# A change to a kernel

A Trainium2 kernel in raw Bass. Each change is traced through the code before it is run; then its result is given, and at the end why.

## The inputs

From the reference program:

~~~python
D_MODEL = 1024
BATCH = 1
SEQ = 512
DEPTH = 1
D_POOL = D_MODEL
POOL_GROUPS = 4
POOL_GROUP_DIM = D_POOL // POOL_GROUPS
POOL_WINDOWS = (2, 4, 8, 16)
D_MLSTM = D_MODEL
MLSTM_HEADS = 4
HEAD_DIM = D_MLSTM // MLSTM_HEADS
N_DIRS = 2
CONV_WIDTH = 5
CHUNK = 128
N_BRANCHES = 2
EPS = 1e-6
NEG_INIT = -1e30
SPLIT_SIZES = (D_POOL, D_POOL, D_MLSTM, D_MLSTM, D_MLSTM, D_MLSTM, D_MLSTM,
               2 * N_DIRS * MLSTM_HEADS, D_MODEL, D_MODEL)
D_IN = 2 * D_POOL + 5 * D_MLSTM + 2 * N_DIRS * MLSTM_HEADS + N_BRANCHES * D_MODEL
DEPTH_2 = 2
HEAD_DIM_2 = 64
A_Q_HEADS = 6
A_KV_HEADS = 2
WINDOW = 128
B_HEADS = 6
MOBA_BLOCK = 256
MOBA_TOPK = 3
MOBA_Q_CHUNK = 64
C_HEADS = 12
FOX_Q_BLOCK = 128
MEM_HEADS = 4
MEM_LEN = 256
EVEN_MIX = (A_Q_HEADS + B_HEADS + MEM_HEADS) * HEAD_DIM_2
ODD_MIX = (C_HEADS + MEM_HEADS) * HEAD_DIM_2
EVEN_IN = sum(EVEN_SPLIT)
ODD_IN = sum(ODD_SPLIT)
N_ALIBI = A_Q_HEADS + B_HEADS
NEG = -1e30
SCALE = HEAD_DIM_2 ** -0.5
def setup_inputs(seed=0):
    out = dict(first_inputs(seed))
    for name, value in second_inputs(seed + 1).items():
        if name != "x":
            out[name + "_2"] = value
    return out
def setup_inputs(seed=0):
    import zlib
    import numpy as np
    out = dict(_drawn_inputs(seed))
    spreads = {}
    factors = {'conv_qk_b': 8.0,
     'b_igate': 8.0,
     'e_norm_2': 8.0,
     'e_qk_norm_2': 8.0,
     'e_sinks_2': 5.937,
     'e_mem_norm_2': 8.0,
     'o_norm_2': 8.0,
     'o_qk_norm_2': 8.0,
     'o_mem_norm_2': 8.0}
    for name, (base, spread) in spreads.items():
        noise = np.random.default_rng([zlib.crc32(name.encode()), seed]).standard_normal(out[name].shape)
        drawn = base * np.exp(spread * noise) if base else spread * noise
        out[name] = __import__('jax').numpy.asarray(drawn.astype(out[name].dtype))
    for name, factor in factors.items():
        out[name] = (out[name] * factor).astype(out[name].dtype)
    return out
~~~

## The kernel

This version passes the check below. Parts that the changes do not touch are left out, as marked.

~~~python
from collections import namedtuple
from contextlib import ExitStack
import numpy as np
import concourse.bass as bass
from concourse import mybir
F32 = mybir.dt.float32
F32R = mybir.dt.float32r
ACT = mybir.ActivationFunctionType
ALU = mybir.AluOpType
AX = mybir.AxisListType
P = 128
D = 1024
KT = D // P
S = 512
TT = S // P
UC = 256
SLOT = KT * UC
SLOTS = 3
EPS = 1e-6
BIG = 1e30
FLOOR = -3e38
HEADS, HD = 4, 256
WINDOWS = (2, 4, 8, 16)
TAPS = 5
# ... lines 25 to 31 stand in the diff
WIN = 128
MEM = 256
MT = MEM // P
A_HEADS, B_HEADS, C_HEADS, M_HEADS = 6, 6, 12, 4
SLOPES = [2.0 ** (-8.0 * (h + 1) / (A_HEADS + B_HEADS)) for h in range(A_HEADS + B_HEADS)]
_widths = [("pre_g", KT), ("conv_w", 16 * TAPS), ("conv_b", 16), ("pool_scale", KT), ("mlstm_g", KT),
# ... lines 38 to 40 left out
VC = {}
# ... lines 42 to 50 left out
Job = namedtuple("Job", "t k0 keys q k bias v sink slot")
# ... lines 52 to 65 left out
def edge_constants():
    out = []
    for w in WINDOWS:
        for t0 in (0, S - PAD):
            for t in range(t0, t0 + PAD):
                lo, hi = max(t - w // 2, 0), min(t + w - 1 - w // 2, S - 1)
# ... lines 72 to 82 left out
        self.eng, self.sem, self.n = eng, sem, 0
# ... lines 84 to 87 left out
def hybrid_block_then_two_attention_layers(nc, A, vecs_d, consts_d, out):
    stack = ExitStack()
    with stack:
        base = (nc.sbuf_base + 63) // 64 * 64
        K = 1024
        def at(name, shape, offset, dt=F32):
            return nc.alloc_sbuf_tensor_at(name, shape, dt, offset=base + offset)
        def sem(name):
            return stack.enter_context(nc.semaphore(name))
        HT, OP, RAW, WHI, R0, R1, R2, R3, R4, CST = (
            0, 32 * K, 64 * K, 88 * K, 112 * K, 128 * K, 144 * K, 160 * K, 177 * K, 193 * K)
        ht_hi = at("ht_hi", [P, KT, S], HT, F32R)
        ht_lo = at("ht_lo", [P, KT, S], HT + 16 * K, F32R)
        op_hi = at("op_hi", [P, KT, S], OP, F32R)
        op_lo = at("op_lo", [P, KT, S], OP + 16 * K, F32R)
# ... lines 103 to 107 left out
        vecs = at("vecs", [P, NVEC], CST + K)
        masks1 = at("masks1", [P, 2, S], CST + 2 * K)
        masks2 = at("masks2", [P, S + P + 2 * WIN], CST + 2 * K)
        causal_r = at("causal_r", [P, P], R3 + 16 * K, F32R)
        ident_r = at("ident_r", [P, P], CST + 6 * K + 512, F32R)
        bones_r = at("bones_r", [P, P], R3 + 16 * K + 512, F32R)
        rowmax = at("rowmax", [64, S], CST + 11 * K)
        csum = at("csum", [C_HEADS, S], CST + 7 * K)
        mkT = at("mkT", [P, 2, MEM], CST + 9 * K)
        mv = at("mv", [P, MT, MEM], CST + 11 * K)
        stats = at("stats", [P, 6, 64], CST + 13 * K)
        gcol = at("gcol", [P, TT, 2, HEADS], CST + 14 * K + 512)
        floorc = at("floorc", [P, TT, 2, HEADS], CST + 14 * K + 640)
        small = at("small", [P, 24], CST + 14 * K + 768)
        xrow = at("xrow", [P, TT, D], R4)
        xnrow = at("xnrow", [P, TT, D], R0)
        rowmax_all = at("rowmax_all", [P, 2, S], CST + 7 * K)
        zaT = at("zaT", [P, KT, S], R0)
        uT = at("uT", [P, KT, UW], R1)
        win_s = at("win_s", [P, 2, UW], R3)
        win_t = at("win_t", [P, 4, S], R3 + 5 * K)
        mixT = at("mixT", [P, KT, S], R1)
        grow = at("grow", [P, 7, S], R2 + 2 * K)
        mergedT = at("mergedT", [P, KT, S], R4)
# ... lines 132 to 144 stand in the diff
        gpost = at("gpost", [P, D], R2)
        junk = at("junk", [P, TT, S], R2 + 4 * K)
        memrow = at("memrow", [P, MT, D], R3)
        memn = at("memn", [P, MT, D], R3 + 8 * K)
        memT = [(at(f"memT_hi{i}", [P, KT, MEM], place, F32R), at(f"memT_lo{i}", [P, KT, MEM], place + 8 * K, F32R))
                for i, place in enumerate((OP, R1))]
        hn_sq = at("hn_sq", [P, 2, S], OP + 16 * K)
        hn_rs = at("hn_rs", [P, 2, S], OP + 20 * K)
        hn_hi = at("hn_hi", [P, 2, S], OP + 24 * K, F32R)
        hn_lo = at("hn_lo", [P, 2, S], OP + 28 * K, F32R)
        zT = at("zT", [P, 2, S], R0)
        frow = at("frow", [P, 3, S], R0)
        pr = at("pr", [P, 6, S], R0 + 4 * K)
        prT = [[at(f"prT{L}{i}", [P, S], place) for i, place in enumerate(places)] for L, places in enumerate((
            (R3 + 8 * K, R3 + 10 * K, R3 + 12 * K, R3 + 14 * K), (CST + 2 * K, CST + 4 * K, CST + 7 * K, R3 + 14 * K)))]
        csum_all = at("csum_all", [P, 3, S], R3 + 8 * K)
        LAYERS = []
        for name, ntile, vcols, voff in (("e", 12, 512, 24 * K), ("o", 14, 768, 28 * K)):
            LAYERS.append((at("qk_" + name, [P, ntile, S], R1), at("v_" + name, [P, TT, vcols], R1 + voff)))
        rowmax_dram = nc.dram_tensor("rowmax_rows", (64, S), F32, kind="Internal").ap()
        csum_dram = nc.dram_tensor("csum_rows", (C_HEADS, S), F32, kind="Internal").ap()
        acc = stack.enter_context(nc.psum_tensor("acc", [P, 4, S], F32))
        aux = stack.enter_context(nc.psum_tensor("aux", [P, 4, S], F32))
# ... lines 168 to 182 left out
        acc_free = sem("acc_evacuated")
# ... lines 184 to 195 left out
        t_ready = sem("t_ready")
        hi_ready = sem("hi_ready")
        lo_ready = sem("lo_ready")
        conv_ready = sem("conv_ready")
        silu_ready = sem("silu_ready")
# ... lines 201 to 206 left out
        rowmax_in = sem("rowmax_in")
        last_rows = sem("last_rows")
        gmT_ready = sem("gmT_ready")
        gcol_ready = sem("gcol_ready")
        floor_ready = sem("floor_ready")
# ... lines 212 to 217 stand in the diff
        rden_ready = sem("rden_ready")
        hf_ready = sem("hf_ready")
        hb_ready = sem("hb_ready")
        hssq_ready = sem("hssq_ready")
        hrs_ready = sem("hrs_ready")
        hbn_ready = sem("hbn_ready")
# ... lines 224 to 254 left out
        plan = {}
        n_, a_ = 0, 0
        for name, units, accs in (("gates", 1, 1), ("u", 4, 4), ("za", 4, 4), ("mix", 1, 4), ("ga", 4, 4), ("pa", 4, 4),
                                  ("qk", 8, 8), ("v", 4, 4), ("ozb", 8, 8), ("gb", 4, 4), ("pb", 4, 4),
                                  ("wout", 4, 4), ("e_mem", 2, 2), ("e_qk", 6, 6), ("e_v", 2, 2),
                                  ("e_z", 4, 4), ("e_out", 4, 4), ("o_mem", 2, 2), ("o_f", 1, 1),
                                  ("o_qk", 7, 7), ("o_v", 3, 3), ("o_z", 4, 4), ("o_out", 4, 4)):
# ... lines 262 to 269 left out
        WIDE = 2 * UC
        WIDE_UNITS = {"v": 4, "wout": 4, "e_v": 2, "e_out": 4, "o_v": 2, "o_out": 4}
        UNIT_DONE, FIRST_HALVES = [], {}
        for name, (n0, a0, units) in plan.items():
# ... lines 274 to 285 left out
        def wide_bank(a, t):
            return acc[:, 2 * ((a + t // 2) % 2) + t % 2, :]
# ... lines 288 to 299 left out
        def wait_split(eng, n):
            eng.wait_ge(w_split_pool if n in BY_POOL else w_split, splits(n))
        def wview(w):
            return w.rearrange("(k p) n -> p k n", p=P)
        W1 = wview(A["w_in"][0])
# ... lines 305 to 310 stand in the diff
            return acc[:, k, :] if k < 4 else aux[:, k - 4, :]
        def logit_bank(p, e):
            return acc[:, 2 * (p % 2) + e, :]
        def trans_bank(e):
            return aux[:, e, :]
        z_bank = aux[:, 2, :]
        out_bank = aux[:, 3, :]
        ROW_TILES = (0, 3, 1, 2)
        JOBS = [[], []]
# ... lines 320 to 338 left out
        for L, q0 in enumerate((10, 12)):
# ... lines 340 to 356 left out
        def _(sp):
# ... lines 358 to 377 left out
            def halves(n, view, cols):
                slot_free(n)
                for half, col in enumerate(cols):
                    dst = raw3[:, n % SLOTS, :, P * half:P * half + P]
# ... lines 382 to 385 left out
                    else:
                        sp.dma_start(dst, view[:, :, col:col + P]).then_inc(w_loaded[n % SLOTS], 16)
            def narrow(n, view, col, width):
                slot_free(n)
                dst = raw[:, n % SLOTS, KT * P:KT * (P + width)].rearrange("p (k c) -> p k c", k=KT)
# ... lines 391 to 415 left out
            def spread_rowmax(h):
                if h:
                    sp.wait_ge(arg_ready, 2 * TT * h)
                for d in range(2):
                    r = 32 * d + h
                    sp.dma_start(rowmax_all[:, d, :], rowmax_dram[r:r + 1, :].to_broadcast([P, S])).then_inc(rowmax_in, 16)
# ... lines 422 to 436 left out
            AQ, AK, AV, BQ, BK, BV, MQ, Z = E_COLS
            tiles = [(AQ + HD2 * j, AQ + HD2 * (j + 3)) for j in range(3)] + [AK]
# ... lines 439 to 448 left out
            tiles = [(Z + HD2 * j, Z + HD2 * (j + 3)) for j in range(3)] + [Z + P * j for j in range(3, KT)]
# ... lines 450 to 453 left out
            for u in range(4):
                cols = WIDE * (u // 2)
# ... lines 456 to 460 left out
                for e in range(2):
                    sp.dma_start(raw4[HD2 * e:HD2 * e + HD2, slot, 0:3, :],
                                 half_rows[e, :, :, cols:cols + WIDE]).then_inc(w_loaded[slot], 16)
                sp.dma_start(raw4[:, slot, 3:4, :],
                             wview(A["e_w_out_2"][0])[:, 3:4, cols:cols + WIDE]).then_inc(w_loaded[slot], 16)
            stage("o_mem", wview(A["o_w_mem_kv_2"][0]), 0)
            CQ, CK, CV, CF, MQ, Z = O_COLS
# ... lines 468 to 478 left out
            def spread(h):
                if h >= 3:
                    last = max(i for i, job in enumerate(JOBS[1]) if job.bias is not None and job.bias[1] == h - 3)
                    sp.wait_ge(nm_ready, len(JOBS[0]) + last + 1)
# ... lines 483 to 503 left out
        def _(pool):
            step = Steps(pool, pool_step)
            def split(n):
                slot = n % SLOTS
                pool.wait_ge(w_loaded[slot], loaded(n))
                for c in range(0, SLOT, SLOT // 4):
                    piece = slice(c, c + SLOT // 4)
# ... lines 511 to 520 left out
            def split_narrow(n, width, groups):
# ... lines 522 to 528 left out
                hi = whi[:, slot, 0:KT * P].rearrange("p (k c) -> p k c", k=KT)
                lo = wlo[:, slot, 0:KT * P].rearrange("p (k c) -> p k c", k=KT)
# ... lines 531 to 550 left out
            nc.gpsimd.tensor_tensor(both[:, :, 32:32 + C_HEADS], src, both[:, :, 0:C_HEADS].bitcast(F32),
                                    ALU.subtract).then_inc(w_split_pool, 1)
# ... lines 553 to 557 left out
        def _(act):
            step = Steps(act, act_step)
            xv = A["x"][0].rearrange("(t p) d -> p t d", p=P)
            seen = {"rssq": 0, "rvar": 0, "tr": 0, "hi": 0, "hn": 0, "exp": 0, "unit": 0}
            def weight_heads(upto):
                while seen["unit"] <= min(upto, UNITS - 1):
# ... lines 564 to 569 left out
                    if n in IN_HALVES:
                        nc.scalar.activation(whi[:, slot, 0:SLOT // 2], raw[:, slot, 0:SLOT // 2], ACT.Copy).then_inc(w_hi_half, 1)
# ... lines 572 to 574 left out
                    else:
                        nc.scalar.activation(whi[:, slot, :], raw[:, slot, :], ACT.Copy).then_inc(w_hi, 1)
            def weight_head_second_half(n):
                slot = n % SLOTS
                nc.scalar.activation(whi[:, slot, SLOT // 2:SLOT], raw[:, slot, SLOT // 2:SLOT], ACT.Copy).then_inc(w_hi, 1)
            def squares(src, dst, tiles, col, wait):
# ... lines 581 to 584 left out
            def square(src, dst, t, col):
                seen["rssq"] += 1
                nc.scalar.activation(dst[:, t, :], src[:, t, :], ACT.Square,
                                     accum_out=small[:, col + t:col + t + 1]).then_inc(rssq_ready, 1)
            def root(c):
                act.wait_ge(rssq_ready, seen["rssq"])
                nc.scalar.activation(small[:, c:c + 1], small[:, c:c + 1], ACT.Sqrt, scale=1.0 / D,
                                     bias=small[:, 14:15]).then_inc(rsd_ready, 1)
# ... lines 593 to 598 left out
            def head(src, dst):
                seen["hi"] += 1
                act.wait_ge(t_ready, seen["hi"])
                nc.scalar.activation(dst, src, ACT.Copy).then_inc(hi_ready, 1)
# ... lines 603 to 619 left out
            for t in (0, 1, 3):
# ... lines 621 to 623 left out
                if t == 1:
                    act.wait_ge(xsq_by_vector, 1)
                    nc.scalar.activation(small[:, 2:3], small[:, 2:3], ACT.Sqrt, scale=1.0 / D,
                                         bias=small[:, 14:15]).then_inc(rsd_ready, 1)
# ... lines 628 to 657 left out
            gmT = aux[:, 3, :].rearrange("p (t k d r) -> p t k d r", t=TT, k=2, d=2)
            for d in range(2):
                nc.scalar.activation(floorc[:, :, d, :], gmT[:, :, 1, d, 0:HEADS], ACT.Exp, scale=-1.0).then_inc(floor_ready, 1)
            weight_heads(n0 + units + 1)
            n0, a0, units = plan["qk"]
            def qk_body(u):
                for half in range(2):
# ... lines 665 to 667 left out
                    evac(u + a0, (a0 + u) % 2, half, cpad[:, j % 4:j % 4 + 1, 2:2 + S], ACT.Copy)
                weight_heads(n0 + u + 2)
            def qk_silu(u):
                for half in range(2):
                    j = u * 2 + half
                    act.wait_ge(conv_ready, j + 1)
                    nc.scalar.activation(qkT[:, j:j + 1, :], cacc[:, j % 4:j % 4 + 1, :], ACT.Silu,
                                         bias=V("conv_b", j)).then_inc(silu_ready, 1)
# ... lines 676 to 678 left out
            for u in range(1, units):
                qk_body(u)
                qk_silu(u - 1)
            qk_silu(units - 1)
            n0, a0, units = plan["v"]
            def rows_of_values(a, dst, cols, mid):
# ... lines 685 to 729 stand in the diff
                weight_heads(n0 + 2 * h + 2)
                if h + 1 < HEADS:
                    decays()
                a += 1
                for half in range(2):
# ... lines 735 to 740 stand in the diff
            memv = A["mem_2"][0].rearrange("(t p) d -> p t d", p=P)
            act.dma_start(memrow[:], memv).then_inc(mem_in, 16)
            act.dma_start(masks2[:], consts_d[:, 2 * P + 2 * S:]).then_inc(masks2_in, 16)
            stage("gb", gbT, ACT.Sigmoid, ("b_merge", KT))
            squares(memrow, memn, MT, 20, lambda t: act.wait_ge(mem_in, 16))
# ... lines 746 to 753 left out
            def post_square(c, t):
# ... lines 755 to 757 left out
                nc.scalar.activation(junk[:, t, :], wide_bank(a0, t), ACT.Square,
                                     accum_out=stats[:, 5, 2 * t + c:2 * t + c + 1]).then_inc(post_ssq, 1)
# ... lines 760 to 766 left out
            heads_of_transposes("e_mem", memT[0][0], MEM, tiles=range(4))
            weight_heads(n0 + 4)
            heads_of_transposes("e_mem", memT[0][0], MEM, tiles=range(4, KT))
# ... lines 770 to 780 left out
            def head_norm_squares(a, half, cols, ahead=0):
# ... lines 782 to 785 left out
                nc.scalar.activation(hn_sq[:, n % 2, 0:cols], acc[:, 2 * (a % 2) + half, 0:cols], ACT.Square).then_inc(sq_ready, 1)
            def head_norm_rsqrt(cols):
                n0 = seen["hn"]
                for n in (n0, n0 + 1):
# ... lines 790 to 792 left out
                    nc.scalar.activation(hn_rs[:, n % 2, 0:cols], aux[:, n % 2, 0:cols], ACT.Ln, scale=1.0 / HD2,
                                         bias=small[:, 14:15]).then_inc(ln_done, 1)
                for n in (n0, n0 + 1):
                    act.wait_ge(ln_done, n + 1)
                    nc.scalar.activation(hn_rs[:, n % 2, 0:cols], hn_rs[:, n % 2, 0:cols], ACT.Exp, scale=-0.5).then_inc(rs_ready, 1)
# ... lines 798 to 811 left out
            for L, name in enumerate("eo"):
                qk, vv = LAYERS[L]
# ... lines 814 to 854 left out
                def probabilities_of(p):
                    for e, job in enumerate(pairs[p]):
# ... lines 857 to 861 left out
                        nc.scalar.activation(tile, tile if job.bias is not None else logit_bank(p, e)[:, 0:job.keys], ACT.Exp,
                                             scale=-1.0, bias=stats[:, 1, i:i + 1],
                                             accum_out=stats[:, 2, i:i + 1]).then_inc(pr_ready, 1)
# ... lines 865 to 892 left out
        def _(dve):
            step = Steps(dve, dve_step)
            seen = {"rssq": 0, "rsd": 0, "tr": 0, "t": 0, "lo": 0, "hn": 0, "arg": 0, "unit": 0}
            v = nc.vector
            def weight_rests(upto):
                while seen["unit"] <= min(upto, UNITS - 1):
                    n = seen["unit"]
                    seen["unit"] += 1
                    if n in BY_POOL:
                        continue
                    slot = n % SLOTS
                    if n in IN_HALVES:
                        dve.wait_ge(w_hi_half, IN_HALVES.index(n) + 1)
                        half = slice(0, SLOT // 2)
                        v.tensor_tensor(wlo[:, slot, half], raw[:, slot, half], whi[:, slot, half].bitcast(F32),
                                        ALU.subtract).then_inc(w_split_half, 1)
                        if n == plan["e_qk"][0]:
                            return
                        weight_rest_second_half(n)
                        continue
                    dve.wait_ge(w_hi, splits(n))
                    v.tensor_tensor(wlo[:, slot, :], raw[:, slot, :], whi[:, slot, :].bitcast(F32),
                                    ALU.subtract).then_inc(w_split, 1)
            def weight_rest_second_half(n):
                slot, half = n % SLOTS, slice(SLOT // 2, SLOT)
                dve.wait_ge(w_hi, splits(n))
                v.tensor_tensor(wlo[:, slot, half], raw[:, slot, half], whi[:, slot, half].bitcast(F32),
                                ALU.subtract).then_inc(w_split, 1)
# ... lines 921 to 923 left out
            def scale_rows(src, dst, t, col):
# ... lines 925 to 928 left out
                v.tensor_scalar(dst[:, t, :], src[:, t, :], c, None, ALU.mult).then_inc(xn_ready, 1)
            def rests_of_transposes(gain, hi, lo, cols, bank=tr_bank, tiles=range(KT)):
                for k in tiles:
                    seen["tr"] += 1
                    dve.wait_ge(tr_hi, seen["tr"])
                    v.scalar_tensor_tensor(lo[:, k, :], bank(k)[:, 0:cols], V(gain, k),
                                           hi[:, k, :].bitcast(F32), ALU.mult, ALU.subtract).then_inc(tr_lo, 1)
            def rest(src, hi, lo):
                seen["lo"] += 1
                dve.wait_ge(hi_ready, seen["lo"])
                v.tensor_tensor(lo, src, hi.bitcast(F32), ALU.subtract).then_inc(lo_ready, 1)
# ... lines 940 to 942 left out
            v.memset(small[:, 12:13], 1.0).then_inc(act_first, 1)
            v.memset(uT[:, :, 0:PAD], 0.0)
            v.memset(small[:, 14:15], EPS).then_inc(eps_ready, 1)
# ... lines 946 to 948 left out
            v.tensor_tensor_reduce(out=xnrow[:, 2, :], in0=xrow[:, 2, :], in1=xrow[:, 2, :], scale=1.0, scalar=0.0,
                                   op0=ALU.mult, op1=ALU.add, accum_out=small[:, 2:3]).then_inc(xsq_by_vector, 1)
# ... lines 951 to 958 left out
            at_ = VC["b_if"]
            v.tensor_scalar(G(0), acc[0:64, 0, :], vecs[0:64, at_:at_ + 1], None, ALU.add)
            v.tensor_scalar(G(1), acc[64:128, 0, :], vecs[64:128, at_:at_ + 1], None, ALU.add).then_inc(acc_free, 1)
# ... lines 962 to 965 left out
            for g, w in enumerate(WINDOWS):
                dve.wait_ge(acc_free, a0 + g + 1)
                for j in (2 * g, 2 * g + 1):
# ... lines 969 to 971 left out
                    cur, lo, hi, shift = 0, 1, UW, 1
                    while 2 * shift < w:
                        lo, hi = lo + shift, hi - shift
# ... lines 975 to 1038 left out
            weight_rests(n0 + 5)
            n0, a0, units = plan["pa"]
            dve.wait_ge(acc_free, a0)
            for u in range(units):
                for half in range(2):
                    dve.wait_ge(acc_ready, u * 2 + 2 * a0 + 1 + half)
                    m = mergedT[:, 2 * u + half, :]
                    ins = v.tensor_tensor(m, acc[:, 2 * ((a0 + u) % 2) + half, :], m, ALU.mult)
                    if half:
                        ins.then_inc(acc_free, 1)
                weight_rests(n0 + u + 2)
            n0, a0, units = plan["qk"]
            dve.wait_ge(acc_free, a0)
            v.memset(cpad[:, :, 0:2], 0.0)
            step(v.memset(cpad[:, :, 2 + S:CW], 0.0))
            for u in range(units):
                dve.wait_ge(acc_free, u + a0 + 1)
                for half in range(2):
                    j = 2 * u + half
                    slot = j % 4
                    if u >= 2:
                        dve.wait_ge(silu_ready, j - 3)
                    out_ = cacc[:, slot, :]
                    step(v.tensor_scalar(out_, cpad[:, slot, 0:S], V("conv_w", j * TAPS), None, ALU.mult))
                    for k in range(1, TAPS):
                        ins = v.scalar_tensor_tensor(out_, cpad[:, slot, k:k + S], V("conv_w", j * TAPS + k), out_,
                                                     ALU.mult, ALU.add)
                        if k < TAPS - 1:
                            step(ins)
                        else:
                            ins.then_inc(conv_ready, 1)
# ... lines 1070 to 1087 stand in the diff
                decay_args(h, 0)
                for j in range(TT):
                    if j + 1 < TT:
                        decay_args(h, j + 1)
# ... lines 1092 to 1107 stand in the diff
                    c = 16 + 2 * (t % 2)
                    dve.wait_ge(den_ready, i + 1)
                    if i == 0:
                        dve.wait_ge(floor_ready, 2)
                    step(v.tensor_tensor(small[:, c:c + 2], small[:, c:c + 2], floorc[:, t, :, h], ALU.max))
                    v.reciprocal(small[:, c:c + 2], small[:, c:c + 2]).then_inc(rden_ready, 1)
                    dve.wait_ge(rden_ready, i + 1)
                    dve.wait_ge(hf_ready, i + 1)
                    v.scalar_tensor_tensor(hrow[:, t, :], aux[:, b + 1, 0:HD], small[:, c + 1:c + 2], hfwd[:, t % 2, :],
                                           ALU.mult, ALU.add).then_inc(hb_ready, 1)
                dve.wait_ge(hrs_ready, h + 1)
                for t in range(TT):
                    ins = v.tensor_scalar(hrow[:, t, :], hrow[:, t, :], small[:, 8 + t:9 + t], None, ALU.mult)
                ins.then_inc(hbn_ready, 1)
                weight_rests(n0 + 2 * h + 2)
                if h + 1 < HEADS:
                    probabilities(h + 1)
                a = a0 + 2 * h + 1
                dve.wait_ge(acc_free, a)
                for half in range(2):
                    dve.wait_ge(zb_ready, 2 * h + half + 1)
# ... lines 1129 to 1134 stand in the diff
                    dve.wait_ge(hT_ready, j + 1)
                    tile_written(v.scalar_tensor_tensor(ogT[:, j, :], aux[:, e, :], V("mlstm_g", j), ogT[:, j, :],
                                                        ALU.mult, ALU.mult))
                weight_rests(n0 + 2 * h + 3)
            for j in range(KT):
                rest(ogT[:, j, :], op_hi[:, j, :], op_lo[:, j, :])
            weight_rests(plan["gb"][0] + 5)
# ... lines 1142 to 1144 left out
            for u in range(units):
                for half in range(2):
                    j = 2 * u + half
                    dve.wait_ge(acc_ready, 2 * (a0 + u) + 1 + half)
                    ins = v.tensor_tensor(gbT[:, j, :], acc[:, 2 * ((a0 + u) % 2) + half, :], gbT[:, j, :], ALU.mult)
# ... lines 1150 to 1152 left out
                    else:
                        step(ins)
# ... lines 1155 to 1157 left out
                weight_rests(n0 + u + 2)
# ... lines 1159 to 1164 left out
            def gain(c, t):
                dve.wait_ge(post_ssq, TT * c + t + 1)
                cols = slice(WIDE * c, WIDE * c + WIDE)
# ... lines 1168 to 1171 left out
            for t in range(TT):
                gain(0, t)
                part = stats[:, 5, 2 * t:2 * t + 1]
                v.tensor_scalar(part, part, 1.0 / D, EPS, ALU.mult, ALU.add).then_inc(post_bias, 1)
# ... lines 1176 to 1178 left out
            for t in range(TT):
# ... lines 1180 to 1184 left out
                v.scalar_tensor_tensor(xrow[:, t, :], orow1[:, t, :], small[:, 4 + t:5 + t], xagain[:, t, :],
                                       ALU.mult, ALU.add).then_inc(x_rows, 1)
# ... lines 1187 to 1200 left out
            def head_norm_split(half, cols):
# ... lines 1202 to 1205 left out
                v.tensor_tensor(hn_lo[:, n % 2, 0:cols], hn_sq[:, n % 2, 0:cols], hn_hi[:, n % 2, 0:cols].bitcast(F32),
                                ALU.subtract).then_inc(sq_split, 1)
            def head_norm_scale(n, a, dst, gain):
                dve.wait_ge(acc_free, a + 1)
                dve.wait_ge(rs_ready, n + 1)
                v.scalar_tensor_tensor(dst, dst, gain, hn_rs[:, n % 2, 0:dst.shape[-1]],
                                       ALU.mult, ALU.mult).then_inc(hn_done, 1)
            done = 0
            for L, name in enumerate("eo"):
                qk, _ = LAYERS[L]
# ... lines 1216 to 1270 left out
                def biased(p, e):
# ... lines 1272 to 1286 left out
                    if job.sink is not None:
                        start = V("sinks", job.sink)
                        if e == 0:
                            at_ = VC["sinks"] + job.sink
                            v.tensor_copy(pr[:, pr_slot(p, 0):pr_slot(p, 0) + 2, job.keys],
                                          vecs[:, at_:at_ + A_HEADS // 2 + 1:A_HEADS // 2])
                    v.tensor_tensor_reduce(out=pr[:, pr_slot(p, e), 0:job.keys], in0=logit_bank(p, e)[:, 0:job.keys],
                                           in1=bias, scale=scale, scalar=start,
                                           op0=ALU.add, op1=ALU.min, accum_out=least).then_inc(nm_ready, 1)
# ... lines 1296 to 1387 left out
        def _(pe):
            seen = {"xn": 0, "tr": 0, "hn": 0}
            mm = nc.tensor.matmul
            def product(out_, w_hi_, w_lo_, x_hi, x_lo, first, last):
                mm(out_, w_hi_, x_hi, start=first, stop=False)
                mm(out_, w_hi_, x_lo, start=False, stop=False)
                return mm(out_, w_lo_, x_hi, start=False, stop=last)
# ... lines 1395 to 1412 left out
            def by_rows(n, a, s, b, x_hi, x_lo, tiles=TT):
                unit_waits(n, a)
                per = tiles // 2
                for t in range(tiles):
                    out_ = acc[:, 2 * b + t // per, UC * (t % per):UC * (t % per) + UC]
# ... lines 1418 to 1491 left out
            for k in range(KT):
                pe.wait_ge(tr_lo, k + 1)
                ins = product(acc[:, 0, :], whi[:, 0, P * k:P * k + P], wlo[:, 0, P * k:P * k + P],
# ... lines 1495 to 1500 left out
            for g in range(4):
                unit_waits(n, a0 + g)
                for m in range(2):
                    for kk in range(2):
                        c = (2 * g + kk) * UC + P * m
                        ins = product(acc[:, 2 * ((a0 + g) % 2) + m, :], whi[:, n % SLOTS, c:c + P], wlo[:, n % SLOTS, c:c + P],
                                      op_hi[:, 2 * g + kk, :], op_lo[:, 2 * g + kk, :], kk == 0, kk == 1)
                    ins.then_inc(acc_ready, 1)
            pe.wait_ge(gm_ready, 1)
            for t in range(TT):
                ins = nc.tensor.transpose(aux[:, 3, P * t:P * t + P], grow[:, 5, P * t:P * t + P], ident[:])
# ... lines 1512 to 1515 left out
            stage("qk", by_channels, ht_hi, ht_lo)
            for c in range(2):
                wide_rows(plan["v"][0] + 2 * c, plan["v"][1] + 2 * c, ht_hi, ht_lo)
            def scores(h):
                if h:
                    pe.wait_ge(hb_ready, TT * h)
                else:
                    pe.wait_ge(silu_ready, 2 * KT)
# ... lines 1524 to 1538 stand in the diff
                    if t >= 2:
                        pe.wait_ge(hb_ready, TT * h + t - 1)
# ... lines 1541 to 1548 stand in the diff
                if h + 1 < HEADS:
                    pe.wait_ge(p_ready, TT * (h + 2))
                for e in range(2):
                    for t in range(TT):
                        ins = nc.tensor.transpose(aux[:, e, P * t:P * t + P], hrow[:, t, P * e:P * e + P], ident[:])
                    ins.then_inc(hT_ready, 1)
# ... lines 1555 to 1557 left out
            for h in range(HEADS):
# ... lines 1559 to 1572 left out
                if h + 1 < HEADS:
                    scores(h + 1)
                channel_half(n % SLOTS, a % 2, 1, ht_hi, ht_lo)
                if h + 1 < HEADS:
                    score_tiles(h + 1, (2, 3))
            output_transposes(HEADS - 1)
# ... lines 1579 to 1582 left out
            def sum_squares(cols):
# ... lines 1584 to 1588 left out
                mm(aux[:, n % 2, 0:cols], bones_r[:], hn_lo[:, n % 2, 0:cols], start=False, stop=True).then_inc(ssq_ready, 1)
                seen["hn"] += 1
            done = 0
            for L, name in enumerate("eo"):
                qk, vv = LAYERS[L]
# ... lines 1594 to 1685 left out
                def logits(p):
                    first = pairs[p][0]
# ... lines 1688 to 1701 left out
                def causal(p):
                    if p >= 2:
                        pe.wait_ge(nm_ready if pairs[p - 2][0].bias is not None else pr_ready, 2 * (done + p - 1))
# ... lines 1705 to 1771 left out
    for half in range(2):
# ... lines 1773 to 1796 left out
~~~

## The check

Each version is built for the chip and then run in the instruction-level simulator with its race detector on. The run must end, and the outputs must be finite and agree with the reference within bounds. A version can fail by a data race, a semaphore race, a deadlock, NaN or inf, wrong values, a read of memory that it has not written, or a refusal by the build. The simulator fills memory that was never written with NaN and refuses most reads of bytes that still belong to an earlier tile. The race detector takes semaphore waits and drains, with what follows from them, as order. Queue order serves between TensorE's matmuls and transposes, except in the row-tile case below; on another engine it does not order a compute instruction's write after an earlier compute instruction's read, whatever the distance. It also counts as data races, when nothing orders them, two engines on one PSUM bank and 32-partition quadrant, reads included; two matmuls from different row tiles of one tiling mode into one bank and quadrant; and two Pool instructions in which different Q7 cores both read or both write the same 16 partitions, the cores being counted from each operand's start partition. A wait on an engine's compute instruction covers its earlier compute instructions. Most reads of SBUF or PSUM bytes last written under another tensor's name are refused, padding included.

## Change 1, to the kernel above

~~~diff
--- before.py
+++ after.py
@@ -25,7 +25,10 @@
 PAD = max(WINDOWS) // 2
 UW = S + 2 * PAD
 CW = S + TAPS - 1
-VW = HD + 1
+VW = HD + 2
+PROB_AT = {(0, 0): 0, (1, 0): 512, (0, 1): 640, (1, 1): 1024, (0, 2): 1280, (1, 2): 1536, (0, 3): 1920, (1, 3): 2048}
+PROB = 2560
+CHUNKS = ((0, 1024), (1024, 1536), (1536, PROB))
 COL_U, COL_ZA, COL_QK, COL_V, COL_O, COL_ZB, COL_GATES, COL_GA, COL_GB = (
     0, D, 2 * D, 4 * D, 5 * D, 6 * D, 7 * D, 7 * D + 16, 8 * D + 16)
 HD2 = 64
@@ -132,13 +135,21 @@
         cpad = at("cpad", [P, 4, CW + 12], OP)
         cacc = at("cacc", [P, 4, S], OP + 10 * K)
         qkT = at("qkT", [P, 2 * KT, S], R1)
-        vrow = at("vrow", [P, TT, HEADS * VW], R3)
         ogT = at("ogT", [P, KT, S], R0)
-        decay = at("decay", [P, 4, S], OP)
-        prob = at("prob", [P, 2, TT, S], OP + 8 * K)
-        hrow = at("hrow", [P, TT, HD], OP + 24 * K)
-        hfwd = at("hfwd", [P, 2, HD], OP + 28 * K)
-        hsq = at("hsq", [P, HD], OP + 30 * K)
+        v_hi = at("v_hi", [P, TT, HEADS * VW], R3, F32R)
+        v_lo = [at(f"v_lo{h}", [P, TT, HD], place, F32R)
+                for h, place in enumerate((R0 + 4 * K, R0 + 8 * K, R0 + 12 * K, OP + 28 * K))]
+        qk_lo = at("qk_lo", [P, 2 * KT, S], R1, F32R)
+        places = [(OP + 20 * K, OP + 24 * K)] + [(R1 + 4 * K * h, R2 + 4 * K * h) for h in range(HEADS - 1)]
+        qk_hi = [[at(f"{n}_hi{h}", [P, 2, S], place, F32R) for n, place in zip("qk", pair)] for h, pair in enumerate(places)]
+        prob = at("prob", [P, PROB], OP)
+        prob_lo = at("prob_lo", [P, PROB], OP, F32R)
+        prob_mid = at("prob_mid_hi", [P, S], OP + 17 * K, F32R)
+        prob_hi = [[at(f"prob_first_hi{h}", [P, 2 * S], first, F32R), prob_mid,
+                    at(f"prob_last_hi{h}", [P, 2 * S], last, F32R)] for h, (first, last) in enumerate(places)]
+        hrow = at("hrow", [P, TT, HD], OP + 10 * K)
+        hfwd = at("hfwd", [P, 2, HD], OP + 14 * K)
+        hsq = at("hsq", [P, HD], OP + 16 * K)
         gbT = at("gbT", [P, KT, S], R2)
         orow1 = at("orow1", [P, TT, D], R0)
         xagain = at("xagain", [P, TT, D], R1)
@@ -212,6 +223,11 @@
         s_ready = sem("s_ready")
         arg_ready = sem("arg_ready")
         d_ready = sem("d_ready")
+        qk_hi_ready = sem("qk_hi_by_scalar")
+        qk_split = sem("qk_split_by_vector")
+        v_hi_ready = sem("v_hi_by_scalar")
+        prob_hi_ready = sem("prob_hi_by_scalar")
+        prob_split = sem("prob_split_by_vector")
         p_ready = sem("p_ready")
         pv_ready = sem("pv_ready")
         den_ready = sem("den_ready")
@@ -305,6 +321,11 @@
         E_IN, O_IN = wview(A["e_w_in_2"][0]), wview(A["o_w_in_2"][0])
         raw3 = raw[:, :, :].rearrange("p s (k c) -> p s k c", k=KT)
         raw4 = raw[:, :, :].rearrange("p s (k c) -> p s k c", k=KT // 2)
+        def heads_tiles(h):
+            return slice(2 * h, 2 * h + 2), slice(KT + 2 * h, KT + 2 * h + 2)
+        def piece(d, j):
+            lo, hi = (P * j, S) if d == 0 else (0, P * (j + 1))
+            return lo, hi, slice(PROB_AT[d, j], PROB_AT[d, j] + hi - lo)
         def tr_bank(k):
             return aux[:, k % 4, :]
         def first_bank(k):
@@ -685,45 +706,64 @@
                 for t in range(TT):
                     act.wait_ge(acc_ready, 2 * a + t + 1)
                     out_, src = dst[:, t, cols], wide_bank(a, t)
-                    if dst is vrow:
+                    if dst is v_hi:
                         out_, src = (z.rearrange("p (h c) -> p h c", h=2) for z in (out_, src))
                         out_ = out_[:, :, 0:HD]
                     ins = nc.scalar.activation(out_, src, ACT.Copy)
-                    if t % 2:
+                    if dst is v_hi:
+                        ins.then_inc(v_hi_ready, 1)
+                    elif t % 2:
                         ins.then_inc(acc_free, 1)
                     if t == 2:
                         weight_heads(mid)
+            def heads_of_qk(h):
+                for part, tiles in enumerate(heads_tiles(h)):
+                    nc.scalar.activation(qk_hi[h][part][:], qkT[:, tiles, :], ACT.Copy).then_inc(qk_hi_ready, 1)
+            def heads_of_probabilities(h):
+                act.wait_ge(p_ready, TT * (h + 1))
+                for c, (lo, hi) in enumerate(CHUNKS):
+                    nc.scalar.activation(prob_hi[h][c][:], prob[:, lo:hi], ACT.Copy).then_inc(prob_hi_ready, 1)
             for c in range(2):
                 weight_heads(n0 + 2 * c + 2)
-                rows_of_values(a0 + 2 * c, vrow, slice(2 * c * VW, 2 * c * VW + 2 * VW), n0 + 2 * c + 3)
+                if c == 0:
+                    act.wait_ge(silu_ready, 2 * KT)
+                    heads_of_qk(0)
+                rows_of_values(a0 + 2 * c, v_hi, slice(2 * c * VW, 2 * c * VW + 2 * VW), n0 + 2 * c + 3)
             def decays():
                 for j in range(TT):
                     for d in range(2):
                         n = seen["exp"]
                         seen["exp"] += 1
-                        w = S - P * j if d == 0 else P * (j + 1)
                         act.wait_ge(arg_ready, n + 1)
-                        tile = decay[:, n % 4, 0:w]
+                        tile = prob[:, piece(d, j)[2]]
                         nc.scalar.activation(tile, tile, ACT.Exp, scale=-1.0).then_inc(d_ready, 1)
             n0, a0, _ = plan["ozb"]
             decays()
+            heads_of_probabilities(0)
             for h in range(HEADS):
                 a = a0 + 2 * h
+                def square_of_row(t):
+                    act.wait_ge(hb_ready, TT * h + t + 1)
+                    nc.scalar.activation(hsq[:], hrow[:, t, :], ACT.Square,
+                                         accum_out=small[:, t:t + 1]).then_inc(hssq_ready, 1)
                 act.wait_ge(acc_free, a)
                 for half in range(2):
                     evac(a, a % 2, half, ogT[:, 2 * h + half:2 * h + half + 1, :], ACT.Sigmoid)
+                    if half == 0 and h + 1 < HEADS:
+                        act.wait_ge(s_ready, TT * (h + 1))
+                        heads_of_qk(h + 1)
                 for t in range(TT):
                     i = TT * h + t
                     b = 2 * (t % 2)
                     act.wait_ge(pv_ready, i + 1)
                     nc.scalar.activation(small[:, 16 + 2 * (t % 2):18 + 2 * (t % 2)], aux[:, b:b + 2, HD],
                                          ACT.Abs).then_inc(den_ready, 1)
+                    if t:
+                        square_of_row(t - 1)
                     act.wait_ge(rden_ready, i + 1)
                     nc.scalar.activation(hfwd[:, t % 2, :], aux[:, b, 0:HD], ACT.Copy,
                                          scale=small[:, 16 + 2 * (t % 2):17 + 2 * (t % 2)]).then_inc(hf_ready, 1)
-                    act.wait_ge(hb_ready, i + 1)
-                    nc.scalar.activation(hsq[:], hrow[:, t, :], ACT.Square,
-                                         accum_out=small[:, t:t + 1]).then_inc(hssq_ready, 1)
+                square_of_row(TT - 1)
                 act.wait_ge(hssq_ready, TT * (h + 1))
                 step(nc.scalar.activation(small[:, 4:8], small[:, 0:4], ACT.Ln, scale=1.0 / HD, bias=small[:, 14:15]))
                 nc.scalar.activation(small[:, 8:12], small[:, 4:8], ACT.Exp, scale=-0.5).then_inc(hrs_ready, 1)
@@ -735,6 +775,8 @@
                     act.wait_ge(acc_ready, 2 * a + 1 + half)
                     bank = acc[:, 2 * (a % 2) + half, :]
                     nc.scalar.activation(bank, bank, ACT.Silu).then_inc(zb_ready, 1)
+                if h + 1 < HEADS:
+                    heads_of_probabilities(h + 1)
                 weight_heads(n0 + 2 * h + 3)
             for j in range(KT):
                 head(ogT[:, j, :], op_hi[:, j, :])
@@ -1070,18 +1112,16 @@
                     if half == 0:
                         weight_rests(n0 + u + 2)
             n0, _, units = plan["v"]
-            step(v.memset(vrow[:, :, :].rearrange("p t (h c) -> p t h c", h=HEADS)[:, :, :, HD:VW], 1.0))
+            ones = v_hi[:, :, :].rearrange("p t (h c) -> p t h c", h=HEADS)[:, :, :, HD:VW]
+            step(v.memset(ones.bitcast(F32), 1.0))
             def decay_args(h, j):
-                if TT * h + j >= 2:
-                    dve.wait_ge(p_ready, TT * h + j - 1)
                 for d in range(2):
-                    lo, hi = (P * j, S) if d == 0 else (0, P * (j + 1))
+                    lo, hi, cols = piece(d, j)
                     w = hi - lo
                     dve.wait_ge(rowmax_in, 32 * (h + 1))
                     mask = masks1[:, 0, 0:w] if d == 0 else masks1[:, 1, S - w:S]
-                    v.scalar_tensor_tensor(decay[:, seen["arg"] % 4, 0:w], rowmax_all[:, d, lo:hi], gcol[:, j, d, h:h + 1],
+                    v.scalar_tensor_tensor(prob[:, cols], rowmax_all[:, d, lo:hi], gcol[:, j, d, h:h + 1],
                                            mask, ALU.subtract, ALU.max).then_inc(arg_ready, 1)
-                    seen["arg"] += 1
             def probabilities(h):
                 if h:
                     dve.wait_ge(pv_ready, TT * h)
@@ -1092,16 +1132,44 @@
                     dve.wait_ge(s_ready, TT * h + j + 1)
                     for d in range(2):
                         n = 2 * (TT * h + j) + d
-                        lo, hi = (P * j, S) if d == 0 else (0, P * (j + 1))
+                        lo, hi, cols = piece(d, j)
                         dve.wait_ge(d_ready, n + 1)
-                        ins = v.scalar_tensor_tensor(prob[:, d, j, lo:hi], aux[:, 2 + j % 2, lo:hi], HD ** -0.5,
-                                                     decay[:, n % 4, 0:hi - lo], ALU.mult, ALU.mult)
+                        ins = v.scalar_tensor_tensor(prob[:, cols], aux[:, 2 + j % 2, lo:hi], HD ** -0.5,
+                                                     prob[:, cols], ALU.mult, ALU.mult)
                     ins.then_inc(p_ready, 1)
-            weight_rests(n0 + units + 1)
+            def rests_of_qk(h):
+                for part, tiles in enumerate(heads_tiles(h)):
+                    dve.wait_ge(qk_hi_ready, 2 * h + part + 1)
+                    v.tensor_tensor(qk_lo[:, tiles, :], qkT[:, tiles, :], qk_hi[h][part][:].bitcast(F32),
+                                    ALU.subtract).then_inc(qk_split, 1)
+            def rests_of_probabilities(h):
+                dve.wait_ge(p_ready, TT * (h + 1))
+                for c, (lo, hi) in enumerate(CHUNKS):
+                    dve.wait_ge(prob_hi_ready, len(CHUNKS) * h + c + 1)
+                    v.tensor_tensor(prob_lo[:, lo:hi], prob[:, lo:hi], prob_hi[h][c][:].bitcast(F32),
+                                    ALU.subtract).then_inc(prob_split, 1)
+            a0 = plan["v"][1]
+            for c in range(2):
+                weight_rests(n0 + 2 * c + 2)
+                if c == 0:
+                    rests_of_qk(0)
+                for t in range(TT):
+                    dve.wait_ge(v_hi_ready, TT * c + t + 1)
+                    for e in range(2):
+                        h = 2 * c + e
+                        ins = v.tensor_tensor(v_lo[h][:, t, :], wide_bank(a0 + 2 * c, t)[:, HD * e:HD * e + HD],
+                                              v_hi[:, t, VW * h:VW * h + HD].bitcast(F32), ALU.subtract)
+                    if t % 2:
+                        ins.then_inc(acc_free, 1)
+                    if t == 2:
+                        weight_rests(n0 + 2 * c + 3)
             dve.wait_ge(consts_in, 32)
             probabilities(0)
+            rests_of_probabilities(0)
             n0, a0, _ = plan["ozb"]
             for h in range(HEADS):
+                if h + 1 < HEADS:
+                    rests_of_qk(h + 1)
                 for t in range(TT):
                     i = TT * h + t
                     b = 2 * (t % 2)
@@ -1129,6 +1197,8 @@
                     og = ogT[:, 2 * h + half, :]
                     ins = v.tensor_tensor(og, acc[:, 2 * (a % 2) + half, :], og, ALU.mult)
                 ins.then_inc(acc_free, 1)
+                if h + 1 < HEADS:
+                    rests_of_probabilities(h + 1)
                 dve.wait_ge(acc_free, a + 1)
                 for e in range(2):
                     j = 2 * h + e
@@ -1524,15 +1594,18 @@
                     pe.wait_ge(floor_ready, 2)
                 score_tiles(h, (0, 1))
             def score_tiles(h, tiles):
+                pe.wait_ge(qk_split, 2 * (h + 1))
+                (q_hi, k_hi), (q_lo, k_lo) = qk_hi[h], (qk_lo[:, tiles_, :] for tiles_ in heads_tiles(h))
                 for j in tiles:
+                    keys = slice(P * j, P * j + P)
                     if j >= 2:
                         pe.wait_ge(p_ready, TT * h + j - 1)
                     for kk in range(2):
-                        ins = mm(aux[:, 2 + j % 2, :], qkT[:, KT + 2 * h + kk, P * j:P * j + P], qkT[:, 2 * h + kk, :],
-                                 start=kk == 0, stop=kk == 1)
+                        ins = product(aux[:, 2 + j % 2, :], k_hi[:, kk, keys], k_lo[:, kk, keys],
+                                      q_hi[:, kk, :], q_lo[:, kk, :], kk == 0, kk == 1)
                     ins.then_inc(s_ready, 1)
             def values(h):
-                pe.wait_ge(p_ready, TT * (h + 1))
+                pe.wait_ge(prob_split, len(CHUNKS) * (h + 1))
                 if h:
                     pe.wait_ge(t_ready, 16 + 2 * h)
                 for t in range(TT):
@@ -1541,8 +1614,14 @@
                     for d in range(2):
                         keys = range(0, t + 1) if d == 0 else range(t, TT)
                         for j in keys:
-                            ins = mm(aux[:, 2 * (t % 2) + d, 0:VW], prob[:, d, j, P * t:P * t + P],
-                                     vrow[:, j, VW * h:VW * h + VW], start=j == keys[0], stop=j == keys[-1])
+                            out_ = aux[:, 2 * (t % 2) + d, 0:VW]
+                            at_ = PROB_AT[d, j] + P * (t - j if d == 0 else t)
+                            c = [i for i, (lo, hi) in enumerate(CHUNKS) if lo <= at_ < hi][0]
+                            p_hi = prob_hi[h][c][:, at_ - CHUNKS[c][0]:at_ - CHUNKS[c][0] + P]
+                            values_hi = v_hi[:, j, VW * h:VW * h + VW]
+                            mm(out_, p_hi, values_hi, start=j == keys[0], stop=False)
+                            mm(out_[:, 0:HD], p_hi, v_lo[h][:, j, :], start=False, stop=False)
+                            ins = mm(out_, prob_lo[:, at_:at_ + P], values_hi, start=False, stop=j == keys[-1])
                     ins.then_inc(pv_ready, 1)
             def output_transposes(h):
                 pe.wait_ge(hbn_ready, h + 1)
~~~

### Trace

1. Hunks in order.
- VW 257→258; PROB_AT, PROB=2560, CHUNKS added.
- vrow, decay and the old prob removed. Added: v_hi (R3), v_lo (R0+4/8/12K, OP+28K), qk_lo over qkT (R1), qk_hi places, prob/prob_lo (OP), prob_mid (OP+17K). hrow moves to OP+10K, hfwd to OP+14K, hsq to OP+16K.
- Five semaphores; heads_tiles and piece.
- Scalar: v_hi evacuation, heads_of_qk, heads_of_probabilities, in-place Exp, square_of_row delayed by one tile.
- Vector: ones memset, decay_args, in-place prob, rests, v_lo, acc_free moved here.
- Tensor: three-product scores and values.

2. Sizes. v_hi: 4·4·258·4 = 16512 bytes from R3 = 160K, so it ends at R3+16K+128. causal_r sits at R3+16K for 512 bytes, bones_r at +16K+512. Previously vrow took 4·1028·4 = 16448 bytes, also past 16K by 64. R4 is 177K. Are causal_r and bones_r written before or after? They belong to the second part's helpers (bones_r for head norms), and their loading lines are left out. The overlap existed with vrow; causal_r had to be written after the last values(3). The new overlap is still only in causal_r's first 128 bytes. The same users read v_hi last in values(3), so the order is kept.

3. Prob layout. Sizes: d0 widths 512,384,256,128; d1 widths 128,256,384,512. (0,0) 0-512; (1,0) 512-640; (0,1) 640-1024; (1,1) 1024-1280; (0,2) 1280-1536; (1,2) 1536-1920; (0,3) 1920-2048; (1,3) 2048-2560. This is exact, and every chunk boundary falls on a piece boundary. Chunk sizes are 1024, 512, 1024, matching prob_hi tiles [2S],[S],[2S].

4. OP map: prob 0-10K; hrow 10-14K; hfwd 14-16K; hsq 16-17K; prob_mid 17-19K; q_hi0 20-24K; k_hi0 24-28K; v_lo3 28-32K. No overlaps. cpad: 4·528·4 = 8448 bytes at OP; cacc at OP+10K to 18K. q_hi0 at OP+20K is clear of both. The op_hi/op_lo writes at the end cover OP 0-32K; head(ogT) writes op_hi over prob/hrow (OP 0-16K), and op_lo covers OP+16-32K.

5. Does the final head write race? op_hi[0] covers OP 0-2K, prob. Its last readers are values(3) reading prob_lo. t_ready comes through hT and hbn, after hb_ready and pv_ready, so Scalar has waited. op_lo at OP+16K-32K covers hsq (Scalar write, whose completion reached Vector through hrs_ready), prob_mid, and v_lo3 read by PE before pv_ready. Ordered.

6. R0 regions: ogT [P,8,S] occupies R0 0-16K, tile j at 2K·j. v_lo0 at R0+4K-8K = ogT tiles 2,3; v_lo1 at tiles 4,5; v_lo2 at tiles 6,7. Head h's Sigmoid evac writes ogT tiles 2h,2h+1. h=1 writes tiles 2,3 while v_lo0 was read by values(0), finished when pv_ready=4; Scalar waited that in head 0. h=2 writes tiles over v_lo1, done in head 1; h=3 over v_lo2. Is v_lo[h] size 4·256·4 = 4K? Yes. Before that, R0 held zaT, R1 mixT, with readers in earlier stages (merge). zaT's last reader precedes `ga`/`pa`, in left-out lines; xnrow likewise. PE reaching v units after them gives order.

7. places: h=0 (OP+20K, OP+24K); h=1 (R1, R2); h=2 (R1+4K, R2+4K); h=3 (R1+8K, R2+8K). qkT is 16 tiles of 2K at R1: q tiles 0-7 at R1 0-16K, k tiles 8-15 at R1+16K = R2 0-16K. q_hi for h=1 is on tiles 0,1 (head 0's q), k_hi on tiles 8,9 (head 0's k). Head h's hi lies over head h-1's qk_lo. heads_of_qk(h+1) waits s_ready ≥ 4(h+1), head h's scores complete, so qk_lo(h) is dead.

8. prob_hi[h] shares places[h]: prob_first_hi{h} at q_hi's place (4K = 1024·4), prob_last_hi at k_hi's. heads_of_probabilities(h) waits p_ready 4(h+1), which follows s_ready for all of head h, so q_hi/k_hi(h) are no longer read by PE. rests_of_qk(h)'s reads precede qk_split. Good. For h=1: prob_first_hi1 at R1 0-4K; read by values(1). Then heads_of_qk(2) goes to R1+4K, no touch.

9. Grow at R2+2K with 7·2K runs to R2+16K: qkT overlapped it already, and gmT read is earlier. Fine.

10. prob_mid is shared across heads: heads_of_probabilities(h+1) writes OP+17K after values(h) finished, since pv_ready 4(h+1) was waited by Scalar. prob itself: probabilities(h+1) waits pv_ready TT·(h+1). Good, and decay_args writes prob over prob_lo: rests were Vector's own, and pv_ready implies PE after prob_split.

11. In-place hazards: heads_of_probabilities reads prob and prob_hi_ready precedes rests. Next head decay_args overwrites prob after pv_ready, which depends on prob_split and so on Scalar reads. Good. Reads under names: qk_lo written in place over qkT; piece reads of `qkT[:, tiles, :]` in head h+1 were last written as qkT by Silu. heads_of_qk(1) reads qkT tiles 2,3,10,11; q_hi1 and k_hi1 wrote tiles 0,1,8,9. Good. In h=3, qkT tiles 6,7,14,15; places for h=3 tiles 4,5,12,13. Good.

12. Who reads prob: Exp writes prob; Vector waits d_ready n+1. decays: n counts; arg_ready n+1. decay_args(h,0), and j+1 before product j. No slot reuse in a head. `rowmax_in` waits; spread_rowmax(h) in sp waits arg_ready 2·TT·h = 8h, unchanged.

13. Vector on first prob write at OP: prior cpad reads (Vector's conv) and cacc reads by Scalar's Silu (cacc at OP+10K-18K, not prob). cpad's Scalar writes precede conv. Vector writing prob after its own cpad reads: queue order does not order write after read on Vector. Since rests_of_qk(0) waits qk_hi_ready, which follows Scalar's silu_ready 16, following conv_ready 16 of Vector, that covers it. hfwd at OP+14K, Scalar over cacc: same engine reads; act waited silu_ready 16. hrow by Vector over cacc: qk_hi_ready covers. q_hi0 written at OP+20K by Scalar: earlier op_hi/op_lo readers are mix/pa matmuls. OP+20K op_lo last used as moving operand for `pa` presumably; Scalar passed qk evac after acc_ready. v_lo3 likewise.

14. v stage bytes: R3 0-16K held win_s/win_t, old. The ones memset is bitcast F32 into an F32R tensor, then read by matmul as F32R; 1.0 is exact. Does anyone wait on the memset? `step` waits. PE sees it through prob_split. rows_of_values writes 0:HD only. Width 258 is even, as F32R seems to want; PSUM 258·4 = 1032 bytes, within a bank.

15. acc_free in v: Scalar no longer increments; Vector increments at t=1 and t=3, i.e. 2 per c, matching 4. Vector reads wide_bank after v_hi_ready, so Scalar's reads precede. rows_of_values still used for e_v/o_v with acc_free by Scalar. Does acc_free counting mix? Vector's increments at 4 v accs: previously Scalar's. Next Scalar increments at ozb: `act.wait_ge(acc_free, a)` at h=0, before evac, orders it. Prior qk increments by Scalar precede PE's v matmuls? Vector's first v increment follows v_hi_ready from Scalar, after its qk evacs. For c=1, same.

16. PSUM bank conflict: Scalar reads wide_bank t, Vector reads the same after v_hi_ready; PE writes another bank. wide_bank(a,t): t=0 → bank 2(a%2); t=1 → +1; PE refills after acc_free covering both. Good.

17. Deadlock in v/ weight flow: Scalar for c=0: weight_heads(n0+2), silu_ready wait, heads_of_qk(0), then evac. silu_ready 16 is its own. Vector: weight_rests(n0+2), rests_of_qk(0), then v_lo, at t=2 weight_rests(n0+3). Scalar at t==2 weight_heads(n0+3). Scalar needs slot free: whi overwritten after unit done; unit n0 done once all t tiles of c=0? wide unit c uses two slots. acc tile t=2 comes with both slots... at mid = n0+3: slot of n0 must be free. In the old code the same heads at t==2 were reached without any v_lo step of Vector. Now PE t=2,3 go to other acc pair, whose acc_free was from qk. Vector's acc_free at t=1 is independent. Good. Then c=1: weight_heads(n0+4), Vector weight_rests(n0+4). At t==2, heads n0+5, rests n0+5. The old Vector went to n0+units+1 = n0+5. Match. Scalar old ended the same.

18. Then Vector probabilities(0): s_ready from scores(0): PE waits silu, floor, qk_split 2. PE scores write aux 2,3; gmT floor read: aux 3, waited. Vector decay_args needs rowmax_in 32, and arg → Scalar decays. Scalar heads_of_probabilities(0) waits p_ready 4; p needs score_tiles(0,(2,3)), whose PE position is in left-out lines (loop 1559-1572). If PE does unit ozb work waiting on something of Scalar's before score tiles 2,3... Scalar now blocks at p_ready 4 before the evac of a=0. Previously Scalar went to evac(a0) after decays. PE work before: channel halves of n into acc a, whose acc_free is from v; no wait for the new evac. The weights of ozb n0, n0+1 are already split (n0v+5). The printed tail shows only one unit's halves between tile pairs, so it is likely free.

19. Head loop. Scalar h: wait acc_free a; evac half 0; wait s_ready 4(h+1+... ) value: `s_ready ≥ TT*(h+1)`, head h's scores, done already. heads_of_qk(h+1), evac half 1. Vector: rests_of_qk(h+1) at loop start waits qk_hi_ready 2h+4. Scalar evac half 0 waits acc_ready of unit a; PE computes it, needs no Vector. Is PE's values(h) before or after unit a's halves? Values waits prob_split, done before. Good.
Head inner loop: t: Scalar Abs den_ready; square_of_row(t-1) waits hb_ready 4h+t, given before Vector's t. Vector at t: den, rden, hf, hb. PE at t≥2 waits hb_ready 4h+t-1. Fine. Abs at t writes small 16+2(t%2); hfwd slot t%2 rewritten at t=2: Vector's read at t=0 is covered by hb_ready 4h+1, waited at square_of_row(0) in t=1. The Abs at t writes small slots read by Vector at t-2: covered too. At t=0 of next head, square_of_row(3) waited. hsq: Square writes hsq repeatedly on Scalar, write after write on one engine, as before; earlier hssq waits only at the end, and the prior code issued them likewise.

20. Abs accesses aux b:b+2 column HD; with PE writing banks for t+1: different pair. But score tiles aux 2,3 for head h+1 vs aux b=2: guarded by hb_ready 4(h+1). scores(h+1) waits hb_ready TT(h+1). output_transposes(h) into aux 0,1 wait hbn. New third read order: is Scalar's aux read of t=3 covered? By Vector's hf_ready then hb_ready. Good.

21. Vector hbn scaling overwrites hrow: waits hrs_ready after all squares. Next head's hrow writes by Vector: PE transposes read hrow; `v` of i=0 head h+1 follows den_ready from values(h+1), which PE ran after; PE completes in order, plus hT_ready waited. Fine.

22. Tail: Scalar: evac zb needs acc_ready of a+1; then heads_of_probabilities(h+1) waits p_ready 4(h+2). Vector: probabilities(h+1) issued before zb multiply. PE: `scores(h+1)`, half 1 of channel, score_tiles(h+1,(2,3)). Scores(h+1) tiles 0,1 then channel half 1. Scalar decays(h+1) is before zb. p_ready for 2,3 needs PE after half 1; no dependence on Scalar evac. PE scores wait qk_split 2(h+2): Vector gave this at loop start. PE output_transposes(h) waits p_ready 4(h+2) then hT. Values(h+1) on PE waits prob_split, after Vector's rests_of_probabilities(h+1), after zb multiply; and t_ready 16+2h. Vector then does transposed multiply: wait hT_ready from output_transposes(h). If output_transposes(h) precedes values(h+1), no cycle; t_ready wait in values(h+1) is for head h's tiles, so it must. Vector's rests_of_probabilities needs heads_of_probabilities on Scalar, which needs p_ready; good. Scalar then weight_heads(n0+2h+3). PE's next unit a+2 before output_transposes(h)? It needs w_split n0+2h+2, given earlier by both (weight_rests(n0+2h+2) before). Good.

23. Race: heads_of_probabilities(h+1) writes prob_first_hi{h+1} over q_hi(h+1): Vector's rests_of_qk(h+1) read q_hi, before p_ready. Yes.
Does heads_of_qk(h+1) overwrite prob_hi? For h=0 it writes R1, R2; prob_hi0 lies in OP, no. For h=1, R1+4K; prob_hi1 at R1. No. Vector's rests_of_qk(h+1) writes qk_lo in R1 tiles 2(h+1): read by Scalar first, qk_hi_ready parts: q part read for q, k for k. Good.

24. The matmul group: first product covers columns 0:258 with start; second 0:256 accumulates; third all, stop. Two groups lie in different banks b+0, b+1. Legal. Stationary p_hi [P keys, P queries]; at_ for d=0: P(t−j) in piece j. d=1: P·t, lo=0. Chunk lookup right: (0,0) t=3: 384 in chunk 0; (0,2) t=3: 1408 in chunk 1.
`for out_` slicing of [P,2,S] tiles versus `prob_hi[h][c][:]` [P,1024] matches. prob_mid appears directly. heads_of_qk output [P,2,S] against qkT slice matches. `(q_lo, k_lo)` unpacks a generator inside a method scope: `qk_lo` free, fine. The class scope does not arise. F32R operands are all written as F32R by Copy or subtraction, except ones via bitcast, whose low-level rounding check is left unseen.

25. Later names: gbT at R2 is written by stage gb Scalar after head 3; prob_last_hi3 at R2+8K read by values(3), pv_ready 16 waited. memrow at R3 via DMA from Scalar over v_hi: PE reads finished by pv_ready 16; Vector's v_hi reads precede. gpost at R2 is loaded by Scalar's queue in left-out lines; old qkT k tile 8 in R2 was free after head 0's scores, and now k_hi1/prob_last_hi1 live at R2 0-4K until values(1). gpost's own writer is after gbT, being on the same bytes. xagain at R1 (0-16K): the old last reader of q tiles 0-7 was the head 3 scores; now prob_first_hi3 at R1+8K is read by values(3), later. Its DMA's wait is unseen; memT[1] at R1 too. No printed line shows an early wait.

26. Weighing: printed lines close slot lives, counts and banks. The riskiest new access is heads_of_qk(h+1) and prob_hi over retired qkT tiles, closed by `act.wait_ge(s_ready, TT * (h + 1))`. Residual risk is in unseen loaders of R1 and the F32R ones bitcast. The forecast is a pass.

Verdict before the run: it passes the check (chance of passing: 70 in 100).

### Result

The version failed with a data race.

~~~text
RaceCondition: Single-core race (core 0)
WRITE(op_hi_51) without proper synchronization with prior op READ(hrow_111) which is PE instruction #2197, but this WRITE is only synchronized with PE instructions through #2196.
Prior Instruction I-7032 :  PE Matmult wait:S[hbn_ready]>=4 out=[dt.float32@aux_set:[[2048, 128], [1, 128]]] in=[dt.float32@ident_56_set:[[128, 128], [1, 128]], dt.float32@hrow_111_set:[[1024, 128], [1, 128]]] start_tensor_calc=True stop_tensor_calc=True is_transpose=True tile_size=(128, 128) tile_position=(0, 0) 
Current Instruction I-1274 : ACT Activation wait:S[t_ready]>=22 out=[dt.float32r@op_hi_51_set+2560:[[4096, 128], [1, 512]]] in=[dt.float32@ogT_85_set+2560:[[4096, 128], [1, 512]], 0, 1, 0] func=ActivationFunctionType.Copy  update:S[hi_ready]++1
~~~

## Trying a fix

The message sets ACT's write of `op_hi` at +2560, which is 5 * 512 and so tile 5, against PE #2197, a transpose reading `hrow` after `hbn_ready` >= 4, so head 3's. The write waits only for `t_ready` >= 22, which is 16 + 6 and belongs to head 2. The change moved `hrow` from OP + 24K, under `op_lo`, to OP + 10K to 14K, under `op_hi` tiles 5 and 6. Tile 6 has the same slip: its wait for 23 covers `hT_ready` 7, while the e = 1 transposes still read all four rows. Vector raises `t_ready` to 24 only after `hT_ready` 8, so a repair can put that wait before tile 5. One wait before the loop covers both tiles and keeps the change's layout; OP's other holes are too small for `hrow`.

~~~diff
--- before.py
+++ after.py
@@ -779,4 +779,5 @@
                     heads_of_probabilities(h + 1)
                 weight_heads(n0 + 2 * h + 3)
+            act.wait_ge(t_ready, 16 + KT)
             for j in range(KT):
                 head(ogT[:, j, :], op_hi[:, j, :])
~~~

The wait for 24 follows all of head 3's transposes, so tiles 5 and 6 no longer meet `hrow` reads. It adds no cycle: tile 7 already waits for 24, and Vector reaches 24 before it waits for any of these `hi_ready` counts. No count or byte changes. The remaining risk is a hidden second race, likeliest in left-out loads of R1 or R2, where `prob_first_hi3` and `prob_last_hi3` now live until `values(3)`. Chance of passing: 80 in 100.

The patched version passed the check.

The run confirms the cause and that nothing else failed the check; the version was not run on a chip. The wait cures the fault and keeps the whole layout. It holds `op_hi` tiles 0 to 4 as well, which need no transpose of head 3, so their copies no longer overlap those transposes. `if j == 5:` before the wait would keep that overlap (not run). The load risk was a guess at left-out lines; this run showed no such race.

## Why change 1 failed

The rule comes from the check: a write after another engine's read needs a semaphore wait that the read's completion leads to. The Trainium skill's architecture page likewise says engines synchronize only through semaphores. Before the change Vector wrote these bytes in `rest`, after its own `dve.wait_ge(hT_ready, j + 1)` had reached 8. A chip could transpose overwritten rows; whether its timing does so was not run.

The trace in hindsight. Step 5 went wrong. It asked whether the final head write races, took of `op_hi` only tile 0 against `prob`, and for it argued that "t_ready comes through hT and hbn, after hb_ready and pv_ready, so Scalar has waited". Step 4 had noted that `op_hi` lands on `hrow`, but no step matched `hrow`'s readers with tiles 5 and 6.

The assumption was that any `t_ready` value implies all transposes are finished. Tile j waits for 17 + j, so the waits of tiles 0 to 5 ask for nothing from head 3. The `pv_ready` waits do cover `prob` and `prob_mid`, but the transposes come after `values(3)`.

Step 21 checked overwriting of `hrow` only by Vector, in the scaling and in the next head's writes. After head 3 the next writer is Scalar. Step 26's claim that the printed lines close slot lives was therefore false. Step 22 also gives a wrong count, without effect here: `values(h + 1)` waits for `t_ready` 18 + 2h, not 16 + 2h.

To carry over. When a buffer moves to other bytes of a region that is refilled later, find which engine writes each covered tile, and check that the waits this engine has passed by then follow from the last read of those bytes, transposes on TensorE included.
